# A change to a kernel

A Trainium2 kernel in raw Bass. Each change is traced through the code before it is run; then its result is given, and at the end why.

## The inputs

From the reference program:

~~~python
D_MODEL = 1024
BATCH = 1
SEQ = 1024
DEPTH = 2
DEC_BATCH = 8
DEC_SEQ = 8
PAST_LEN = 4096
PAGE_SIZE = 128
HEAD_DIM = 64
H_RET = 6
H_SB = 5
H_FOX = 5
D_RET = H_RET * HEAD_DIM
D_SB = H_SB * HEAD_DIM
D_FOX = H_FOX * HEAD_DIM
D_MIX = D_RET + D_SB + D_FOX
IN_WIDTHS = (D_RET, D_RET, D_RET, D_RET, D_SB, D_SB, D_SB, D_SB, D_FOX, D_FOX, D_FOX, D_FOX, H_FOX)
IN_COLS = 4 * D_MIX + H_FOX
PLE_DIM = 256
Q_BLOCK = 128
RET_CHUNK = 128
ROPE_BASE = 10000.0
EPS = 1e-6
kernel_name = "hymba_retention_stickbreak_fox_step"
F32 = jnp.float32
_drawn_inputs = setup_inputs
def setup_inputs(seed: int = 0) -> dict:
    key = jax.random.key(seed)
    ks = jax.random.split(key, 24)
    n_pages = PAST_LEN // PAGE_SIZE
    used = DEC_BATCH * n_pages
    n_pool = used + max(1, used // 4)
    perm = jax.random.permutation(ks[0], n_pool)
    page_table = perm[:used].reshape(DEC_BATCH, n_pages).astype(jnp.int32)
    nrm = jax.random.normal
    return {
        "x_prompt": nrm(ks[1], (BATCH, SEQ, D_MODEL), F32),
        "x_sample": nrm(ks[2], (DEC_BATCH, DEC_SEQ, D_MODEL), F32),
        "state_ret": 0.3 * nrm(ks[3], (DEPTH, DEC_BATCH, H_RET, HEAD_DIM, HEAD_DIM), F32),
        "cache_sb_k": nrm(ks[4], (DEPTH, n_pool, PAGE_SIZE, H_SB, HEAD_DIM), F32),
        "cache_sb_v": nrm(ks[5], (DEPTH, n_pool, PAGE_SIZE, H_SB, HEAD_DIM), F32),
        "cache_fox_k": nrm(ks[6], (DEPTH, n_pool, PAGE_SIZE, H_FOX, HEAD_DIM), F32),
        "cache_fox_v": nrm(ks[7], (DEPTH, n_pool, PAGE_SIZE, H_FOX, HEAD_DIM), F32),
        "cache_fox_logf": jax.nn.log_sigmoid(3.0 + nrm(ks[8], (DEPTH, n_pool, PAGE_SIZE, H_FOX), F32)),
        "page_table": page_table,
        "p_prompt": nrm(ks[9], (DEPTH, BATCH, SEQ, PLE_DIM), F32),
        "p_sample": nrm(ks[10], (DEPTH, DEC_BATCH, DEC_SEQ, PLE_DIM), F32),
        "g_norm": 1.0 + 0.05 * nrm(ks[11], (DEPTH, D_MODEL), F32),
        "w_in": nrm(ks[12], (DEPTH, D_MODEL, IN_COLS), F32) * D_MODEL ** -0.5,
        "b_f": jax.random.uniform(ks[13], (DEPTH, H_FOX), F32, 1.0, 5.0),
        "g_ret_gn": 1.0 + 0.05 * nrm(ks[14], (DEPTH, D_RET), F32),
        "g_fox_q": 1.0 + 0.05 * nrm(ks[15], (DEPTH, HEAD_DIM), F32),
        "g_fox_k": 1.0 + 0.05 * nrm(ks[16], (DEPTH, HEAD_DIM), F32),
        "w_out": nrm(ks[17], (DEPTH, D_MIX, D_MODEL), F32) * D_MIX ** -0.5,
        "w_pe": nrm(ks[18], (DEPTH, PLE_DIM, D_MODEL), F32) * PLE_DIM ** -0.5,
        "g_pe": 1.0 + 0.05 * nrm(ks[19], (DEPTH, D_MODEL), F32),
        "w_pg": nrm(ks[20], (DEPTH, D_MODEL, D_MODEL), F32) * D_MODEL ** -0.5,
    }
def setup_inputs(seed=0):
    import zlib
    import numpy as np
    out = dict(_drawn_inputs(seed))
    spreads = {}
    factors = {'cache_fox_logf': 3.857, 'g_ret_gn': 2.69, 'g_fox_q': 8.0, 'g_pe': 4.871}
    for name, (base, spread) in spreads.items():
        noise = np.random.default_rng([zlib.crc32(name.encode()), seed]).standard_normal(out[name].shape)
        drawn = base * np.exp(spread * noise) if base else spread * noise
        out[name] = __import__('jax').numpy.asarray(drawn.astype(out[name].dtype))
    for name, factor in factors.items():
        out[name] = (out[name] * factor).astype(out[name].dtype)
    return out
~~~

## The kernel

This version passes the check below. Parts that the changes do not touch are left out, as marked.

~~~python
from contextlib import ExitStack
import numpy as np
import concourse.bass as bass
from concourse import mybir
F32 = mybir.dt.float32
BF16 = mybir.dt.bfloat16
I32 = mybir.dt.int32
ALU = mybir.AluOpType
ACT = mybir.ActivationFunctionType
AX = mybir.AxisListType.X
P = 128
D = 1024
# ... lines 13 to 18 left out
SEQS, NEW = 8, 8
ROWS = SEQS * NEW
HD = 64
HR, HA = 6, 5
DR, DA = HR * HD, HA * HD
PAGES = 32
PAST = PAGES * P
PLE = 256
EPS = 1e-6
# ... lines 28 to 33 stand in the diff
SEG_NAMES = ["rq", "rk", "rv", "rg", "sv", "sg", "sq", "sk", "fg", "fq", "fk", "fv"]
IN_RET = ("sv", "sg")
SEG_COL = dict(rq=0, rk=DR, rv=2 * DR, rg=3 * DR, sq=4 * DR, sk=4 * DR + DA, sv=4 * DR + 2 * DA,
# ... lines 37 to 40 left out
ALL_SEGS = SEG_NAMES + ["out0", "out1", "pg0", "pe0", "pg1", "pe1"]
DVE_EVACUATES = {"rq", "rk", "rg", "sg", "fg", "out0", "out1", "pe0", "pe1"}
# ... lines 43 to 49 left out
def evac_count(seg, t):
    same = (seg in DVE_EVACUATES)
    before = [s for s in ALL_SEGS[:ALL_SEGS.index(seg)] if (s in DVE_EVACUATES) == same]
    return len(before) * TILES + t + 1
# ... lines 54 to 77 left out
def tables():
# ... lines 79 to 89 left out
    t = {}
    t["ident"] = np.eye(P)
    t["earlier"] = j < i
# ... lines 93 to 99 stand in the diff
    t["row_grow"] = np.exp((r[:, None] + 1.0 - P) * log_g)
    t["key_decay"] = np.exp((P - 1.0 - r[:, None]) * log_g) / 8
    t["row_grow_new"] = np.exp((k[:, None] + 1.0 - NEW) * log_g)
# ... lines 103 to 109 left out
    t["before"] = i < j
# ... lines 111 to 124 left out
SLOTS = 8
BY_ACT = 4
# ... lines 127 to 133 stand in the diff
    return b * len(engine_blocks) + sum(m <= n for m in engine_blocks)
def is_first(b):
    return isinstance(b, int) and b == 0
# ... lines 137 to 139 left out
        self.eng, self.sem, self.n, self.base = eng, sem, 0, 0
# ... lines 141 to 146 left out
def step_program(nc, x_prompt, x_sample, state_ret, cache_sb_k, cache_sb_v, cache_fox_k,
                 cache_fox_v, cache_fox_logf, page_table, p_prompt, p_sample, g_norm, w_in, b_f,
# ... lines 149 to 156 left out
    with ExitStack() as ctx:
        def sb(name, shape, dt=F32):
            return ctx.enter_context(nc.sbuf_tensor(name, shape, dt))
        def sem(name):
            return ctx.enter_context(nc.semaphore(name))
# ... lines 162 to 165 left out
        reset = sb("reset", [P, HI * SLOT], BF16)
        pages = sb("pages", [1, SEQS * PAGES], I32)
        page_rows = sb("page_rows", [P, 2], I32)
# ... lines 169 to 191 left out
        def const(name, *shape):
            at, n = places[name]
            return cut(C, at, *shape) if shape else C[:, at:at + n]
        ident = const("ident")
        ones = const("ones")
        cos_t, sin_t = const("cos", TILES, HD), const("sin", TILES, HD)
# ... lines 198 to 234 left out
        ringK = [spare[:, 0:PG8 * DA], branch[:, 0:PG8 * DA]]
        kT_d = [branch[:, PG8 * DA + n * 512:PG8 * DA + (n + 1) * 512] for n in range(5)] + \
            [spare[:, PG8 * DA + n * 512:PG8 * DA + (n + 1) * 512] for n in range(SLOTS - 5)]
        ringV = cut(branch, 2 * PG8 * DA, 2, PG8 * DA)
        at = 4 * PG8 * DA
        NZ = HI * SLOT
        zs = branch[:, at:at + NZ]
        soft = branch[:, at + NZ:at + 2 * NZ]
        later = branch[:, at + 2 * NZ:at + 3 * NZ]
# ... lines 244 to 249 left out
        forget = cut(work, 3904, HA, SEQS * PAGES)
        new_bias = cut(work, 5184, SEQS, HA, NEW)
        page_logf = cut(work, 4096, 2, P, HA)
        page_sum = cut(branch, 12800, 2, HA, P)
# ... lines 254 to 259 left out
        ps = ctx.enter_context(nc.psum_tensor("ps", [P, 8, 512], F32))
# ... lines 261 to 270 left out
        rows_in = sem("rows_in")
        rows_next = sem("rows_next")
        logf_in = [sem(f"logf_in{i}") for i in range(2)]
        stored = {k: sem(f"stored_{k}") for k in ("sb", "fox")}
        v_in = {k: [sem(f"v_in{i}_{k}") for i in range(2)] for k in ("sb", "fox")}
# ... lines 276 to 315 left out
        att_scores = {k: sem(f"att_scores_{k}") for k in ("sb", "fox")}
        att_first = {k: sem(f"att_first_{k}") for k in ("sb", "fox")}
        att_probs = {"sb": sem("att_probs_sb")}
# ... lines 319 to 322 left out
        att_turned = {k: sem(f"att_turned_{k}") for k in ("sb", "fox")}
        attT_ready = {k: sem(f"attT_ready_{k}") for k in ("sb", "fox")}
        att_out = {k: sem(f"att_out_{k}") for k in ("sb", "fox")}
        att_copied = {k: sem(f"att_copied_{k}") for k in ("sb", "fox")}
        att_back = {k: sem(f"att_back_{k}") for k in ("sb", "fox")}
        att_done = {k: sem(f"att_done_{k}") for k in ("sb", "fox")}
        steps_sem = sem("steps_sem")
        dec = {}
        other_kind = {"sb": ("fold_ready", "fold_out", "bias_ready", "den_ready"),
                      "fox": ("soft_act", "sum_ready", "expo_ready")}
        for k in ("sb", "fox"):
            dec[k] = {n: sem(f"{n}_{k}") for n in (
                "k0", "k1", "v_last0", "v_last1", "new_turned", "new_ready", "new_scored", "q_ready", "kt_ready",
                "kt_act", "kt_dve", "scores_done", "rows_out", "z_turned", "z_drained", "fold_ready", "fold_out", "bias_ready",
                "soft_in", "soft_act", "soft_ready", "sum_ready", "expo_ready", "probs_ready",
                "v_used", "pv_done", "last_summed", "o_emptied", "loaded", "den_ready")
                      if n not in other_kind[k]}
# ... lines 340 to 347 stand in the diff
        x_half_in = [sem(f"x_half_in{i}") for i in range(2)]
        p_in = sem("p_in")
# ... lines 350 to 362 left out
        KIND = {ATT_S: "sb", ATT_F: "fox", DEC_S: "sb", DEC_F: "fox"}
        CACHE = {"sb": (cache_sb_k, cache_sb_v), "fox": (cache_fox_k, cache_fox_v)}
# ... lines 365 to 375 left out
        def back_bank(kind, t):
            return 7 if kind == "sb" else 6 + t % 2
# ... lines 378 to 383 stand in the diff
        def bank2(first, n=1024):
            return ps[:, first:first + 2, :].rearrange("p b c -> p (b c)")[:, 0:n]
        block = ctx.enter_context(nc.Block())
        @block.sync
        def _(sp):
# ... lines 389 to 396 stand in the diff
                if users:
                    sp.wait_ge(proj_ready, TILES * (ALL_SEGS.index(users[-1]) + 1))
# ... lines 399 to 402 left out
                else:
                    n, c = 512, int(seg[-1])
                    src = {"ou": w_out, "pg": w_pg, "pe": w_pe}[seg[:2]][L, :, c * 512:(c + 1) * 512]
                    kc = PLE // P if seg[:2] == "pe" else KC
                sp.dma_start(W[W_OF[seg]][:, 0:kc, 0:n], src.rearrange("(k p) n -> p k n", p=P))\
                    .then_inc(w_loaded[W_OF[seg]], 16)
            def load_k(L, kind, b, g, pages_of_group=PG8):
                cache = CACHE[kind][0]
                s = dec[kind]
# ... lines 412 to 419 stand in the diff
                sp.wait_ge(proj_ready, TILES * (8 if kind == "sb" else 12))
                load_k(L, kind, 0, 0)
                if kind == "sb":
                    load_weights(L, "fq")
                sp.wait_ge(phase_sem, 4 * ((ATT_S if kind == "sb" else ATT_F) + 1))
                for g in range(1, GROUPS):
                    load_k(L, kind, 0, g, PG8 - BY_ACT)
                with sp.Fori(1, SEQS) as b:
                    for g in range(GROUPS):
                        load_k(L, kind, b, g)
# ... lines 430 to 437 stand in the diff
                sp.dma_start(decoded_rows[kind], decoded_dram[0 if kind == "sb" else 1])\
                    .then_inc(dec[kind]["loaded"], 16)
            def load_first(layer):
                sp.dma_start(W[0][:, :, 0:DR], w_in[layer, :, 0:DR].rearrange("(k p) n -> p k n", p=P))\
                    .then_inc(first_w, 16)
                sp.dma_start(gT[:, 0, :], g_norm[layer].rearrange("(k p) -> p k", p=P),
                             allow_slow_non_contiguous=True).then_inc(first_w, 16)
            load_first(0)
            with sp.Fori(0, DEPTH) as L:
                for dst, src in (
# ... lines 448 to 452 left out
                    sp.dma_start(dst, src, allow_slow_non_contiguous=True).then_inc(vec_loaded, 16)
                load_weights(L, "rk")
                for pr in range(QP):
                    sp.dma_start(s0[:, pr], state_ret[L, :, 2 * pr:2 * pr + 2].rearrange(
# ... lines 457 to 460 left out
                sp.wait_ge(phase_sem, 4 * (DEC_S + 1))
# ... lines 462 to 465 left out
                decode_loads(L, "fox")
                sp.wait_ge(phase_sem, 4 * (DEC_F + 1))
                load_weights(L, "out1")
                sp.dma_start(p_nat[:, 0:NT, :], p_prompt[L, 0].rearrange("(t p) c -> p t c", p=P))\
                    .then_inc(p_in, 16)
                sp.dma_start(p_nat[0:ROWS, SAMPLE, :], p_sample[L].rearrange("b s c -> (b s) c"))\
                    .then_inc(p_in, 16)
                sp.wait_ge(x_saved, 32 * (L + 1))
                for n in range(2 * TILES):
                    c, t = n // TILES, n % TILES
                    if n == 2:
                        load_decoded(L, "fox")
                    if n >= 2:
                        sp.wait_ge(emptied_dve, evac_count("out0", 0) + n - 2)
                    sp.dma_start(x_half[0:rows(t), n % 2, :], residual_dram[
# ... lines 481 to 486 left out
                sp.wait_ge(proj_ready, TILES * (ALL_SEGS.index("pg1") + 1))
                load_first(DEPTH - 1)
                sp.wait_ge(arrived, 4 * (L + 1))
                sp.sem_inc(last_sem, 1)
                sp.sem_clear(range(phase_sem.num, last_sem.num + 1))
                sp.sem_inc(layer_go, 1)
            sp.wait_ge(first_w, 32 * (DEPTH + 1))
        @block.gpsimd
        def _(pool):
# ... lines 496 to 501 left out
            nc.gpsimd.memset(reset[:].rearrange("p (r s) -> p r s", s=SLOT)[:, :, SLOT - 1:SLOT],
# ... lines 503 to 505 left out
                    .then_inc(x_in[i], 16)
            pool.dma_start(O[0:ROWS, SAMPLE, :], x_sample.rearrange("b s d -> (b s) d")).then_inc(x_in[-1], 16)
# ... lines 508 to 514 stand in the diff
                pool.dma_start(residual_dram[0:SEQ].rearrange("(t p) d -> p t d", p=P),
                               O[:, 0:NT, :]).then_inc(x_saved, 16)
                pool.dma_start(residual_dram[SEQ:SEQ + ROWS], O[0:ROWS, SAMPLE, :]).then_inc(x_saved, 16)
# ... lines 518 to 549 left out
                for u, (t, i, h) in enumerate(UNITS):
# ... lines 551 to 553 left out
                    pool.tensor_tensor(s[:, t * P:n], s[:, t * P:n], const("before"), ALU.mult).then_inc(att_cut, 1)
# ... lines 555 to 557 left out
                    pool.tensor_scalar(rests[u % 2][:, 0:n], s, -1.0, 1.0, ALU.mult, ALU.add).then_inc(att_rest, 1)
                phase_over(pool, ATT_S)
                def load_values(kind):
                    cache = CACHE[kind][1]
# ... lines 562 to 569 stand in the diff
                            load_group(b, g)
                    for g in range(2):
                        load_group(SEQS - 1, g)
# ... lines 573 to 605 left out
                for half in range(2):
                    pool.indirect_dma_start(
                        page_logf[:, half].rearrange("p s h -> p (s h)"), None,
                        cache_fox_logf.rearrange("l n s h -> (l n) (s h)"),
                        bass.IndirectOffsetOnAxis(page_rows[:, half:half + 1], 0)).then_inc(logf_in[half], 16)
                for half in range(2):
                    await_dma(logf_in[half], 16 * (L + 1))
                phase_over(pool, ATT_F)
                load_values("fox")
                phase_over(pool, DEC_F)
                decoded_store("fox")
                assert stores == STORES
                pool.tensor_scalar(page_rows[:], page_rows[:], n_pool, None, ALU.add).then_inc(rows_next, 1)
# ... lines 619 to 623 left out
        def _(pe):
            pe.wait_ge(consts_in, 32)
            pe.wait_ge(set_up, 3)
            def turn_normed(norm, t):
# ... lines 628 to 631 left out
                for k in range(KC):
                    ins = pe.transpose(ps[:, 6 + k // 4, (k % 4) * P:(k % 4) * P + R],
                                       scaled[0:R, m % 2, k * P:(k + 1) * P], ident[0:R, 0:R])
                ins.then_inc(norm_turned, 1)
            def turn_mixed(t):
# ... lines 637 to 641 left out
                for k in range(KC):
                    ins = pe.transpose(ps[:, 6 + k // 4, (k % 4) * P:(k % 4) * P + R],
                                       O[0:R, t, k * P:(k + 1) * P], ident[0:R, 0:R])
# ... lines 645 to 648 left out
            def segment_start(seg, t, L):
# ... lines 650 to 653 left out
                elif t == 0:
# ... lines 655 to 785 left out
            def attention(phase, L):
# ... lines 787 to 800 left out
                def turn(u):
# ... lines 802 to 806 left out
                    for j in range(t + 1):
                        ins = pe.transpose(ps[:, 4 + j // 4, (j % 4) * P:(j % 4 + 1) * P],
                                           src[:, u % 2, j * P:(j + 1) * P], ident)
                    ins.then_inc(att_turned[kind], 1)
                def weigh(u):
# ... lines 812 to 816 left out
                    elif c == 0 and kind == "fox" and i >= 2:
                        pe.wait_ge(att_done[kind], i - 1)
                    heads = [(a, 2 * c + a) for a in range(2) if 2 * c + a < HA]
                    for j in range(t + 1):
                        for a, hh in heads:
                            ins = pe.matmul(ps[a * HD:(a + 1) * HD, out_bank(kind, t), c * P:(c + 1) * P],
# ... lines 823 to 825 left out
                                            skip_group_check=True)
                    ins.then_inc(att_out[kind], 1)
                def back(t):
# ... lines 829 to 834 left out
                    for c in range(QP):
                        w = min(P, DA - c * P)
                        ins = pe.transpose(ps[:, back_bank(kind, t), c * P:c * P + w], att_oT[kind][0:w, c * P:(c + 1) * P],
                                           ident[0:w, 0:w])
# ... lines 839 to 860 left out
            def decode(phase, L):
# ... lines 862 to 864 left out
                for c, at in enumerate((0, 2 * HD, 4 * HD, HD, 3 * HD)):
                    pe.transpose(ps[:, 6, c * ROWS:(c + 1) * ROWS], q_new[:, at:at + P], ident[0:ROWS, 0:ROWS])
                for c in range(3):
                    w = min(P, DA - c * P)
                    ins = pe.transpose(ps[0:w, 7, c * ROWS:(c + 1) * ROWS], k_new[:, c * P:c * P + w],
                                       ident[0:ROWS, 0:ROWS])
                ins.then_inc(s["new_turned"], 1)
                def new_scores():
# ... lines 873 to 877 left out
                    if kind == "fox":
                        for half in range(2):
# ... lines 880 to 894 stand in the diff
                        if kk == 0:
                            pe.wait_ge(s[f"k{g % 2}"], PG8 * 16 * (b * 2 + g // 2 + 1))
                        if not is_first(b) or n >= 2:
# ... lines 898 to 900 left out
                        for m in range(4):
                            at = (5 * m + kk) * P
                            ins = pe.transpose(ps[:, n % 2, m * P:(m + 1) * P], ringK[g % 2][:, at:at + P],
                                               ident)
                        ins.then_inc(s["kt_ready"], 1)
                def score(b, g):
                    n = 5 * g + 4
                    pe.wait_ge(s["kt_act"], taken(ACT_BLOCKS, b, n))
                    if not is_first(b) or any(m <= n for m in DVE_BLOCKS):
                        pe.wait_ge(s["kt_dve"], taken(DVE_BLOCKS, b, n))
                    if g == 0:
# ... lines 912 to 919 stand in the diff
                        ins = pe.matmul(ps[q:q + 32, bank, :], q_now[:, kk, :], kT_d[(5 * g + kk) % SLOTS],
                                        start=True, stop=True, tile_position=(0, q), skip_group_check=True)
                    ins.then_inc(s["scores_done"], 1)
                def turn_rows(b, j):
# ... lines 924 to 930 stand in the diff
                                           z_rows[:, 2 if j == 4 else j % 2, m * P:(m + 1) * P], ident)
                    ins.then_inc(s["z_turned"], 1)
                def fold_first(b):
                    if kind == "fox":
                        pe.wait_ge(s["soft_in"], b + 1)
                        pe.transpose(ps[:, 6, 0:P], row_max[:], ident).then_inc(s["fold_ready"], 1)
# ... lines 937 to 948 stand in the diff
                                  stop=True).then_inc(s["bias_ready"], 1)
                def weigh(b, g):
# ... lines 951 to 956 left out
                    if isinstance(b, int) and b == SEQS - 1 and g >= 2:
                        values = ringK[g % 2]
                        pe.wait_ge(s[f"v_last{g % 2}"], PG8 * 16)
                    else:
                        values = ringV[:, g % 2]
                        pe.wait_ge(v_in[kind][g % 2], PG8 * 16 * (b * 2 + g // 2 + 1 + L * (SEQS * 2 - 1)))
                    for first in range(0, PG8, 4):
                        for four in PV_ROUNDS:
                            for a, (h, p) in enumerate(four):
                                c = (first + p) * DA + h * HD
                                ins = pe.matmul(out(h, a), pr[:, h, :, g * PG8 + first + p], values[:, c:c + HD],
                                                start=False, stop=False, tile_position=(0, 32 * a),
                                                skip_group_check=True)
# ... lines 970 to 972 left out
                    for h in range(HA):
                        ins = pe.matmul(out(h, h % 4), pr[0:ROWS, h, :, PAGES], v_new[:, h * HD:(h + 1) * HD],
                                        start=False, stop=True, tile_position=(0, 32 * (h % 4)),
                                        skip_group_check=True)
                    if kind == "fox":
                        pe.wait_ge(s["den_ready"], b + 1)
                        for h, a in [(0, 0), (1, 1), (2, 2), (3, 3), (4, 0), (4, 1), (4, 2), (4, 3)]:
                            q = 32 * a
                            ins = pe.matmul(ps[q:q + NEW, 4, P + h // 4:P + h // 4 + 1],
                                            small[:, 40 + h * NEW:40 + (h + 1) * NEW], ones[:, 0:1],
                                            start=True, stop=True, tile_position=(0, q),
                                            skip_group_check=True)
                    ins.then_inc(s["pv_done"], 1)
                def sequence(b, before=None, two_before=None):
                    turn_blocks(b, range(0, 5))
                    if before is not None:
                        fold_first(before)
# ... lines 990 to 992 left out
                    if two_before is not None:
                        weigh(two_before, 3)
                    score(b, 0)
# ... lines 996 to 1006 stand in the diff
                    if before is not None:
                        weigh(before, 0)
# ... lines 1009 to 1012 left out
                    if before is not None:
                        weigh(before, 1)
# ... lines 1015 to 1018 left out
                    if before is not None:
                        weigh(before, 2)
# ... lines 1021 to 1030 left out
                pe.matmul(ps[0:NEW, 0, :], const("by_row"), decoded[:, :, 1, :], start=True, stop=True)\
                    .then_inc(s["last_summed"], 1)
                phase_over(pe, phase)
            with pe.Fori(0, DEPTH) as L:
# ... lines 1035 to 1050 left out
                for t in range(TILES):
# ... lines 1052 to 1054 left out
                    for k in range(2):
                        ins = pe.transpose(ps[:, 3 + t % 2, k * P:k * P + R],
                                           p_nat[0:R, t, k * P:(k + 1) * P], ident[0:R, 0:R])
# ... lines 1058 to 1065 left out
        def _(act):
# ... lines 1067 to 1080 left out
            def turned_to(seg, t):
# ... lines 1082 to 1089 left out
                elif seg[0] == "r":
# ... lines 1091 to 1254 left out
            def decode(phase, L):
                kind = KIND[phase]
                s = dec[kind]
                def bring_keys(g):
                    if g >= 2:
# ... lines 1260 to 1267 stand in the diff
                        act.wait_ge(s["kt_ready"], b * BLOCKS + n + 1)
                        if n >= SLOTS:
                            act.wait_ge(s["scores_done"], b * GROUPS + (n - SLOTS) // 5 + 1)
                        elif not is_first(b):
                            act.wait_ge(s["scores_done"], b * GROUPS + (n - SLOTS + BLOCKS) // 5 + 1 - GROUPS)
                        act.activation(kT_d[n % SLOTS], ps[:, n % 2, :], ACT.Copy).then_inc(s["kt_act"], 1)
                def take_rows(b, j):
                    act.wait_ge(s["scores_done"], b * GROUPS + min(j, 3) + 1)
                    if not is_first(b) or 2 <= j < 4:
# ... lines 1277 to 1280 left out
                def soften(b):
                    if kind == "sb":
                        act.wait_ge(s["soft_in"], b + 1)
                        act.activation(soft, soft, ACT.Exp).then_inc(s["soft_act"], 1)
                        act.wait_ge(s["soft_act"], b * 2 + 1)
                        act.activation(soft, soft, ACT.Ln, bias=1.0).then_inc(s["soft_act"], 1)
                def exponentiate(b):
                    act.wait_ge(s["soft_ready"], b + 1)
                    act.wait_ge(s["o_emptied"], b + 1)
                    act.activation(probs, zs, ACT.Exp).then_inc(s["probs_ready"], 1)
                def sequence(b, before=None):
                    take_blocks(b, (0, 1))
                    if before is not None:
                        soften(before)
                    take_blocks(b, (4,))
                    if is_first(b):
# ... lines 1297 to 1300 left out
                    if is_first(b):
                        bring_keys(3)
                    take_blocks(b, (10, 12))
                    if before is not None:
                        exponentiate(before)
# ... lines 1306 to 1349 left out
        def _(dve):
# ... lines 1351 to 1353 left out
            def bc(ap, shape):
                return ap.unsqueeze(len(shape) - 1).broadcast_to(shape)
# ... lines 1356 to 1363 left out
            def normed(norm, t):
                m, R = norm * TILES + t, rows(t)
                dve.wait_ge(norm_turned, m + 1)
                dve.tensor_tensor(xT[:, :, t * P:t * P + R],
                                  bank2(6).rearrange("p (k n) -> p k n", k=KC)[:, :, 0:R],
                                  bc(gT[:, norm, :], [P, KC, R]), ALU.mult).then_inc(norm_out, 1)
# ... lines 1370 to 1382 left out
            def project(segs):
                for seg in segs:
# ... lines 1385 to 1388 left out
                    for t in range(TILES):
# ... lines 1390 to 1429 left out
                        elif seg in ("fq", "fk"):
# ... lines 1431 to 1434 left out
                            dve.tensor_reduce(small[0:R, 5:10], squares[0:R], AX, ALU.add).then_inc(head_sums, 1)
# ... lines 1436 to 1453 left out
                        elif seg[:3] == "out":
                            if seg == "out0" and t == 4:
                                gate_decoded("fox").then_inc(sample_mixed, 1)
# ... lines 1457 to 1470 left out
                        elif seg[:2] == "pe":
                            c = int(seg[-1])
                            dve.wait_ge(proj_ready, n + 1)
                            dve.wait_ge(emptied_act, evac_count("pg" + seg[-1], t))
# ... lines 1475 to 1491 left out
            def retention():
# ... lines 1493 to 1498 left out
                def mask(t):
# ... lines 1500 to 1504 left out
                    to = (masked_new[0:R] if new else masked[:, t % 2]).rearrange("p (c a) n -> p c a n", a=2)
                    for a in range(2):
                        src = ps[0:R, a, 0:QP * P].rearrange("p (c n) -> p c n", c=QP)[:, :, 0:R]
                        dve.tensor_tensor(to[:, :, a, :], src, upto, ALU.mult).then_inc(masked_r, 1)
# ... lines 1509 to 1527 left out
                def centre(t):
# ... lines 1529 to 1532 left out
                    for a in range(2):
                        out = ps[0:R, INNER_BANKS[a], 0:QP * HD].rearrange("p (c d) -> p c d", c=QP)
                        to = o.rearrange("p (c a) d -> p c a d", a=2)[:, :, a, :]
# ... lines 1536 to 1547 left out
                    dve.tensor_tensor(o, o, bc(small[0:R, 36:42], [R, HR, HD]), ALU.subtract).then_inc(centred_r, 1)
                def square_sums(t):
                    R = rows(t)
                    dve.wait_ge(squares_r, t + 1)
                    dve.tensor_reduce(small[0:R, 30:36], ret_sq[0:R], AX, ALU.add).then_inc(sums_r, 1)
# ... lines 1553 to 1562 left out
                def own_values(h):
                    if h >= 1:
                        dve.wait_ge(new_state_ready, h)
                    dve.tensor_tensor(v_seq, v_r[0:ROWS, SAMPLE, h * HD:(h + 1) * HD].unsqueeze(1).broadcast_to(
                        [ROWS, SEQS, HD]), bc(own, [ROWS, SEQS, HD]), ALU.mult).then_inc(v_seq_ready, 1)
                def own_cross(h):
                    dve.wait_ge(cross_ready, h + 1)
                    dve.tensor_tensor(cross, ps[0:ROWS, OWN_BANK, :].rearrange("p (b e) -> p b e", b=SEQS),
                                      bc(own, [ROWS, SEQS, HD]), ALU.mult).then_inc(cross_emptied, 1)
                    dve.wait_ge(cross_emptied, h + 1)
                    link(dve.tensor_reduce(cross_sum[:, h, :], cross.rearrange("p b e -> p e b"), AX, ALU.add))
                def own_state(h):
# ... lines 1575 to 1577 left out
                    dve.tensor_tensor(mine, mine, ps[q, OWN_BANK, :], ALU.add).then_inc(new_state_out, 1)
# ... lines 1579 to 1607 left out
            def attention(phase, L):
# ... lines 1609 to 1625 left out
                def largest(u):
# ... lines 1627 to 1630 left out
                    link(dve.tensor_tensor(diag, diag, const("after_neg"), ALU.add))
# ... lines 1632 to 1635 left out
                def finish(t):
# ... lines 1637 to 1640 left out
                    if kind == "fox":
                        link(dve.reciprocal(small[:, 60:65], small[:, 50 + (t % 2) * HA:50 + (t % 2 + 1) * HA]))
                        o3 = out.rearrange("p (h d) -> p h d", h=HA)
                        link(dve.tensor_tensor(o3, o3, bc(small[:, 60:65], [P, HA, HD]), ALU.mult))
                    dve.tensor_tensor(out, out, o, ALU.mult).then_inc(att_done[kind], 1)
                for u, (t, i, h) in enumerate(UNITS):
# ... lines 1647 to 1651 left out
                    if kind == "fox" and h == 4 and 1 <= i <= 2:
# ... lines 1653 to 1657 left out
            def page_sums(L, half):
                dve.wait_ge(logf_in[half], 16 * (L + 1))
                for h in range(HA):
                    x = page_logf[:, half, :, h][:, ::-1]
                    ins = dve.tensor_tensor_scan(page_sum[:, half, h, :][:, ::-1], ones, x, 0.0, ALU.mult,
                                                 ALU.add)
# ... lines 1664 to 1666 left out
                dve.wait_ge(page_ready, half + 1)
# ... lines 1668 to 1672 left out
            def forget_sums(L):
                for half in range(2):
                    dve.wait_ge(page_carry, half + 1)
                    link(dve.tensor_tensor(page_sum[:, half], page_sum[:, half],
                                           page_logf[:, half].rearrange("p s h -> p h s"), ALU.subtract))
# ... lines 1678 to 1686 stand in the diff
                link(dve.memset(qd, 0.0))
                link(dve.memset(kT_new, 0.0))
# ... lines 1689 to 1696 left out
                zr = zs.rearrange("p (r s) -> p r s", s=SLOT)
                z4 = zs.rearrange("p (h i s) -> p h i s", h=HA, i=NEW)
                new_rows = new_bias[0:ROWS].rearrange("p b h i -> p b (h i)")
                def prepare():
                    if kind == "fox":
                        forget_sums(L)
                    link(dve.memset(row_max[:], 0.0))
                    link(dve.memset(zr[ROWS:P, :, PAGES:SLOT], NEG))
                    neg = const("new_neg_" + kind, SEQS, NEW)[0:ROWS]
                    for h in range(HA):
                        link(dve.tensor_copy(new_bias[0:ROWS, :, h, :], neg))
                    if kind == "fox":
                        for h in range(HA):
                            link(dve.tensor_scalar(new_bias[0:ROWS, :, h, :], new_bias[0:ROWS, :, h, :],
                                                   neg_c[0:ROWS, SAMPLE, h:h + 1], None, ALU.add))
                    dve.wait_ge(s["new_scored"], 1)
                    new_z = ps[0:ROWS, 4, 0:3 * P].rearrange("p (c b x) -> p b c x", c=3, b=SEQS)
                    for c in range(3):
                        to = new_rows[:, :, 2 * NEW * c:min(HI, 2 * NEW * (c + 1))]
                        link(dve.tensor_tensor(to, to, new_z[:, :, c, 0:to.shape[2]], ALU.add))
# ... lines 1717 to 1719 left out
                    if kind == "fox":
# ... lines 1721 to 1725 left out
                def take_blocks(b, blocks):
                    for n in blocks:
# ... lines 1728 to 1730 left out
                        elif not is_first(b):
                            dve.wait_ge(s["scores_done"], b * GROUPS + (n - SLOTS + BLOCKS) // 5 + 1 - GROUPS)
                        dve.tensor_copy(kT_d[n % SLOTS], ps[:, n % 2, :]).then_inc(s["kt_dve"], 1)
                def drain(b, j):
                    dve.wait_ge(s["z_turned"], 5 * b + j + 1)
                    if j == 0 and not is_first(b):
                        dve.wait_ge(s["probs_ready"], b)
                    by_pair = zr[:, :, 0:PAGES].rearrange("p r (g m two) -> p g r m two", g=GROUPS, two=2)
# ... lines 1739 to 1750 left out
                def soften_first(b):
                    link(dve.tensor_copy(zr[0:ROWS, :, PAGES], new_rows[:, b]))
                    dve.wait_ge(s["z_drained"], 5 * b + 5)
                    if kind == "sb":
                        dve.scalar_tensor_tensor(soft, zs, -1.0, zs, ALU.mult, ALU.min).then_inc(s["soft_in"], 1)
                    else:
                        fb = forget[:, :, bass.ds(b * PAGES, PAGES)].unsqueeze(2).broadcast_to(
                            [P, HA, NEW, PAGES])
                        link(dve.tensor_tensor(z4[:, :, :, 0:PAGES], z4[:, :, :, 0:PAGES], fb, ALU.add))
                        dve.tensor_reduce(row_max[:, 0:HI], zr, AX, ALU.max).then_inc(s["soft_in"], 1)
                def soften(b):
                    if kind == "sb":
                        dve.wait_ge(s["soft_act"], 2 * b + 2)
# ... lines 1764 to 1769 stand in the diff
                        dve.tensor_scalar(small[0:HI, 120:120 + HI], ident[0:HI, 0:HI], small[0:HI, 180:181], None,
                                          ALU.mult).then_inc(s["fold_out"], 1)
# ... lines 1772 to 1779 stand in the diff
                            .then_inc(s["soft_ready"], 1)
                def denominators(b):
                    if kind == "fox":
                        dve.wait_ge(s["probs_ready"], b + 1)
                        dve.tensor_reduce(small[:, 40:40 + HI], probs.rearrange("p (r s) -> p r s", s=SLOT), AX,
                                          ALU.add).then_inc(s["den_ready"], 1)
                def take(b):
# ... lines 1787 to 1790 left out
                    else:
                        link(dve.reciprocal(small[:, 182:184], ps[:, 4, P:P + 2]))
                        link(dve.tensor_tensor(decoded[:, b], o, bc(small[:, 182:184], [P, 2, HD]), ALU.mult))
                    dve.memset(ps[:, 4, 0:P], 0.0).then_inc(s["o_emptied"], 1)
                def sequence(b, before=None, two_before=None):
                    queries(b, before is None)
                    take_blocks(b, (2, 3))
                    if before is None:
                        prepare()
                    else:
                        soften(before)
                    if two_before is not None:
                        take(two_before)
                    if before is not None:
                        exponents(before)
                    take_blocks(b, (11,))
                    drain(b, 0)
                    if before is not None:
                        denominators(before)
# ... lines 1810 to 1818 left out
                first = link.n - 2 * DECODE_STEPS[kind]
                with dve.Fori(2, SEQS) as b:
                    link.turn(b, DECODE_STEPS[kind], first)
                    sequence(b, b - 1, b - 2)
                    assert link.n == DECODE_STEPS[kind], (kind, link.n)
                link.turn(SEQS, DECODE_STEPS[kind], first)
# ... lines 1825 to 1860 left out
_INS = ["x_prompt", "x_sample", "state_ret", "cache_sb_k", "cache_sb_v", "cache_fox_k", "cache_fox_v",
        "cache_fox_logf", "page_table", "p_prompt", "p_sample", "g_norm", "w_in", "b_f", "g_ret_gn",
# ... lines 1863 to 1887 left out
~~~

## The check

Each version is built for the chip and then run in the instruction-level simulator with its race detector on. The run must end, and the outputs must be finite and agree with the reference within bounds. A version can fail by a data race, a semaphore race, a deadlock, NaN or inf, wrong values, a read of memory that it has not written, or a refusal by the build. The simulator fills memory that was never written with NaN and refuses most reads of bytes that still belong to an earlier tile.

## Change 1, to the kernel above

~~~diff
--- before.py
+++ after.py
@@ -28,6 +28,8 @@
 NEG = -1e30
 PG8 = 8
 GROUPS = PAGES // PG8
+QUAD = 4
+QUADS = PAGES // QUAD
 HI = HA * NEW
 SLOT = PAGES + 1
 QP = HR // 2
@@ -93,7 +95,8 @@
     t["negones"] = -np.ones((P, P))
     t["ones"] = np.ones((P, P))
     t["neg_upto"] = -1.0 * (j <= i)
-    t["later_page"] = (j // PAGES == i // PAGES) & (j > i)
+    page_of = QUAD * (r % QUADS) + r // 32
+    t["later_page"] = (j // QUADS % 4 == i // QUADS % 4) & (page_of[:, None] > page_of[None, :])
     t["neg_upto_new"] = (-1.0 * ((j // NEW == i // NEW) & (j <= i)))[:, :ROWS]
     t["cos"] = np.concatenate([np.cos(ang), np.cos(ang)], -1)
     t["sin"] = np.concatenate([-np.sin(ang), np.sin(ang)], -1)
@@ -127,7 +130,8 @@
 DVE_BLOCKS = (2, 3, 11, 13, 15, 17, 19)
 PV_ROUNDS = [[(0, 0), (1, 0), (2, 0), (3, 0)], [(4, 0), (1, 1), (2, 1), (3, 1)], [(0, 1), (4, 1), (2, 2), (3, 2)],
              [(0, 2), (1, 2), (4, 2), (3, 3)], [(0, 3), (1, 3), (2, 3), (4, 3)]]
-DECODE_STEPS = {"sb": 3, "fox": 5}
+DECODE_STEPS = {"sb": 5, "fox": 5}
+OTHERS = 144
 def taken(engine_blocks, b, n):
     if n < 0:
         b, n = b - 1, n + BLOCKS
@@ -340,8 +344,6 @@
         page_ready = sem("page_ready")
         page_carry = sem("page_carry")
         forget_part = sem("forget_part")
-        forget_turned = sem("forget_turned")
-        forget_ready = sem("forget_ready")
         mixed_turned = sem("mixed_turned")
         sample_mixed = sem("sample_mixed")
         mixed_out = sem("mixed_out")
@@ -378,6 +380,10 @@
         def weighed(u):
             t, i, h = UNITS[u]
             return QP * i + h // 2 + 1
+        def page_place(ring, p):
+            return ring[32 * (p % QUAD):32 * (p % QUAD + 1), p // QUAD * QUAD * DA:(p // QUAD + 1) * QUAD * DA]
+        def page_of(cache, L, pg):
+            return cache[L, bass.ds(pg, 1)].rearrange("a (s r) h d -> s (a r h d)", r=QUAD)
         def page_numbers(engine, at, n):
             span = pages[0:1, at:at + n] if isinstance(at, int) else pages[0:1, bass.ds(at, n)]
             return nc.values_load_multi_w_load_instructions(span, engines=[engine])[1]
@@ -389,8 +395,10 @@
             sp.dma_start(O[:, 0, :], x_prompt[0, 0:P]).then_inc(x_in[0], 16)
             sp.dma_start(C[:], consts).then_inc(consts_in, 16)
             sp.dma_start(pages[:], page_table.rearrange("b p -> (b p)").unsqueeze(0)).then_inc(consts_in, 16)
-            sp.dma_start(page_rows[:], page_table.rearrange("(a b) p -> (b p) a", a=2),
-                         allow_slow_non_contiguous=True).then_inc(rows_in, 16)
+            by_quad = page_table.rearrange("(x b) (q a) -> a b q x", x=2, a=QUAD)
+            for a in range(QUAD):
+                sp.dma_start(page_rows[32 * a:32 * (a + 1), :], by_quad[a],
+                             allow_slow_non_contiguous=True).then_inc(rows_in, 16)
             sp.wait_ge(consts_in, 32)
             def load_weights(L, seg):
                 users = same_buffer(seg)
@@ -412,8 +420,7 @@
                 if not (isinstance(b, int) and 4 * b + g < 2):
                     sp.wait_ge(s["kt_ready"], b * 20 + 5 * (g - 1))
                 for p, pg in enumerate(page_numbers(mybir.EngineType.SP, b * PAGES + g * PG8, pages_of_group)):
-                    sp.dma_start(ringK[g % 2][:, p * DA:(p + 1) * DA],
-                                 cache[L, bass.ds(pg, 1)].rearrange("a s h d -> s (a h d)"))\
+                    sp.dma_start(page_place(ringK[g % 2], p), page_of(cache, L, pg))\
                         .then_inc(s[f"k{g % 2}"], 16)
             def decode_loads(L, kind):
                 s = dec[kind]
@@ -430,8 +437,7 @@
                 for g in range(2, GROUPS):
                     sp.wait_ge(s["kt_ready"], (SEQS - 1) * BLOCKS + 5 * (g + 1))
                     for p, pg in enumerate(page_numbers(mybir.EngineType.SP, (SEQS - 1) * PAGES + g * PG8, PG8)):
-                        sp.dma_start(ringK[g % 2][:, p * DA:(p + 1) * DA],
-                                     CACHE[kind][1][L, bass.ds(pg, 1)].rearrange("a s h d -> s (a h d)"))\
+                        sp.dma_start(page_place(ringK[g % 2], p), page_of(CACHE[kind][1], L, pg))\
                             .then_inc(s[f"v_last{g % 2}"], 16)
             def load_decoded(L, kind):
                 sp.wait_ge(stored[kind], 16 * HA * (L + 1))
@@ -508,7 +514,7 @@
             pool.wait_ge(consts_in, 32)
             for arrived_x in x_in:
                 pool.wait_ge(arrived_x, 16)
-            pool.wait_ge(rows_in, 16)
+            pool.wait_ge(rows_in, 16 * QUAD)
             pool.sem_inc(rows_next, 1)
             with pool.Fori(0, DEPTH) as L:
                 stores = 0
@@ -562,8 +568,7 @@
                     def load_group(b, g):
                         await_dma(dec[kind]["v_used"], b * GROUPS + g + 1)
                         for p, pg in enumerate(page_numbers(mybir.EngineType.Pool, b * PAGES + g * PG8, PG8)):
-                            pool.dma_start(ringV[:, g % 2, p * DA:(p + 1) * DA],
-                                           cache[L, bass.ds(pg, 1)].rearrange("a s h d -> s (a h d)"))\
+                            pool.dma_start(page_place(ringV[:, g % 2], p), page_of(cache, L, pg))\
                                 .then_inc(v_in[kind][g % 2], 16)
                     with pool.Fori(0, SEQS - 1) as b:
                         for g in range(GROUPS):
@@ -880,15 +885,6 @@
                             pe.wait_ge(page_ready, half + 1)
                             pe.matmul(ps[:, 6 + half, 0:HA], const("later_page"), page_sum[:, half, :, 0],
                                       start=True, stop=True).then_inc(page_carry, 1)
-                def turn_forget():
-                    for h in range(HA):
-                        pe.wait_ge(forget_part, 2)
-                        if h >= 2:
-                            pe.wait_ge(forget_ready, h - 1)
-                        for half in range(2):
-                            ins = pe.transpose(ps[:, 6 + h % 2, half * P:(half + 1) * P], page_sum[:, half, h, :],
-                                               ident)
-                        ins.then_inc(forget_turned, 1)
                 def turn_blocks(b, blocks):
                     for n in blocks:
                         g, kk = n // 5, n % 5
@@ -912,8 +908,6 @@
                         pe.wait_ge(s["q_ready"], b + 1)
                     if not is_first(b) or g >= 2:
                         pe.wait_ge(s["rows_out"], 5 * b + g - (1 if g >= 2 else 0) if g else 5 * b)
-                    if g == 1 and not is_first(b):
-                        pe.wait_ge(s["soft_ready"], b)
                     for kk in range(5):
                         bank = 3 if kk == 4 else (5 if g % 2 else 2)
                         q = 32 * (g if kk == 4 else kk)
@@ -924,7 +918,7 @@
                     pe.wait_ge(s["rows_out"], 5 * b + j + 1)
                     if j >= 2:
                         pe.wait_ge(s["z_drained"], 5 * b + j - 1)
-                    elif not is_first(b):
+                    elif not is_first(b) and kind == "fox":
                         pe.wait_ge(s["soft_ready"], b)
                     for m in range(4):
                         ins = pe.transpose(ps[:, 6 + j % 2, m * P:(m + 1) * P],
@@ -937,12 +931,11 @@
                 def fold(b):
                     if kind == "sb":
                         pe.wait_ge(s["sum_ready"], b + 1)
-                        for c in range(3):
-                            cols = slice(c * 440, c * 440 + 440)
-                            pe.matmul(ps[:, 5 + c, 0:440], const("earlier"), soft[:, cols], start=True, stop=False)
-                            ins = pe.matmul(ps[:, 5 + c, 0:440], const("negones"), later[:, cols], start=False,
-                                            stop=True)
-                        ins.then_inc(s["expo_ready"], 1)
+                        quads = later.rearrange("p (r s) -> p r s", s=SLOT)[:, :, 0:SLOT:QUAD]
+                        out = ps[:, 4, OTHERS:OTHERS + HI * (QUADS + 1)].rearrange("p (r q) -> p r q", r=HI)
+                        pe.matmul(out, const("before"), quads, start=True, stop=False, skip_group_check=True)
+                        pe.matmul(out[:, :, 0:QUADS], const("earlier"), quads[:, :, 1:], start=False, stop=True,
+                                  skip_group_check=True).then_inc(s["expo_ready"], 1)
                     else:
                         pe.wait_ge(s["fold_out"], b + 1)
                         pe.matmul(ps[:, 6, P:P + HI], ones[0:HI, :], small[0:HI, 120:120 + HI], start=True,
@@ -996,11 +989,7 @@
                     turn_blocks(b, range(8, 10))
                     if before is not None:
                         fold(before)
-                    elif kind == "fox":
-                        turn_forget()
                     turn_blocks(b, range(10, 13))
-                    if before is None and kind == "fox":
-                        pe.wait_ge(forget_ready, HA)
                     turn_rows(b, 0)
                     score(b, 1)
                     turn_blocks(b, range(13, 15))
@@ -1260,8 +1249,7 @@
                         act.wait_ge(s["kt_ready"], 5 * (g - 1))
                     numbers = page_numbers(mybir.EngineType.Activation, g * PG8 + PG8 - BY_ACT, BY_ACT)
                     for p, pg in enumerate(numbers, PG8 - BY_ACT):
-                        nc.scalar.dma_start(ringK[g % 2][:, p * DA:(p + 1) * DA],
-                                            CACHE[kind][0][L, bass.ds(pg, 1)].rearrange("a s h d -> s (a h d)"))\
+                        nc.scalar.dma_start(page_place(ringK[g % 2], p), page_of(CACHE[kind][0], L, pg))\
                             .then_inc(s[f"k{g % 2}"], 16)
                 def take_blocks(b, blocks):
                     for n in blocks:
@@ -1678,9 +1666,13 @@
                     dve.tensor_tensor(page_sum[:, half], page_sum[:, half],
                                       bc(ps[:, 6 + half, 0:HA], [P, HA, P]), ALU.add).then_inc(forget_part, 1)
             def turned_forget():
-                for h in range(HA):
-                    dve.wait_ge(forget_turned, h + 1)
-                    dve.tensor_copy(forget[:, h, :], ps[:, 6 + h % 2, 0:2 * P]).then_inc(forget_ready, 1)
+                dve.wait_ge(forget_part, 2)
+                for half in range(2):
+                    for h in range(HA):
+                        rows_of = page_sum[:, half, h, :].rearrange("p (s r) -> p r s", r=QUAD)
+                        to = forget[:, h, half * P:(half + 1) * P].rearrange("p (j r) -> p r j", r=QUAD)
+                        for k in range(QUAD):
+                            link(dve.transpose(to[:, k, :], rows_of[:, k, :]))
             def decode(phase, L):
                 kind = KIND[phase]
                 s = dec[kind]
@@ -1764,6 +1756,8 @@
                         link(dve.scalar_tensor_tensor(soft, zs, 0.0, soft, ALU.max, ALU.add))
                         dve.tensor_tensor_scan(later[:, ::-1], reset[:, ::-1], soft[:, ::-1], 0.0, ALU.mult,
                                                ALU.add).then_inc(s["sum_ready"], 1)
+                        dve.wait_ge(s["sum_ready"], b + 1)
+                        link(dve.tensor_tensor(zs, zs, later, ALU.subtract))
                     else:
                         dve.wait_ge(s["fold_ready"], b + 1)
                         link(dve.tensor_reduce(small[0:HI, 180:181], ps[0:HI, 6, 0:P], AX, ALU.max, negate=True))
@@ -1772,8 +1766,11 @@
                 def exponents(b):
                     if kind == "sb":
                         dve.wait_ge(s["expo_ready"], b + 1)
-                        z3 = zs.rearrange("p (c n) -> p c n", c=3)
-                        dve.tensor_tensor(z3, z3, ps[:, 5:8, 0:440], ALU.add).then_inc(s["soft_ready"], 1)
+                        others = ps[:, 4, OTHERS:OTHERS + HI * (QUADS + 1)].rearrange("p (r q) -> p r q", r=HI)
+                        zq = zr[:, :, 0:PAGES].rearrange("p r (q k) -> p r q k", k=QUAD)
+                        link(dve.tensor_tensor(zq, zq, bc(others[:, :, 0:QUADS], [P, HI, QUADS, QUAD]), ALU.subtract))
+                        dve.tensor_tensor(zr[:, :, PAGES], zr[:, :, PAGES], others[:, :, QUADS], ALU.subtract)\
+                            .then_inc(s["soft_ready"], 1)
                     else:
                         dve.wait_ge(s["bias_ready"], b + 1)
                         dve.tensor_tensor(zr, zr, bc(ps[:, 6, P:P + HI], [P, HI, SLOT]), ALU.add)\
~~~

### Trace

1. The hunks in order.
- Constants: `QUAD = 4` and `QUADS = 8` are added.
- Tables: `later_page` is rebuilt.
- `DECODE_STEPS["sb"]` goes from 3 to 5, and `OTHERS = 144` is added.
- Semaphores `forget_turned` and `forget_ready` are deleted.
- `page_place` and `page_of` are added.
- `page_rows` is loaded by 4 DMAs, and `rows_in` is awaited at 64.
- Four K/V loads into `ringK` and `ringV` use the new layout.
- PE: `turn_forget` is removed (banks 6, 7), the `soft_ready` wait in `score` g==1 is removed, and the one in `turn_rows` is kept for fox only. The sb `fold` moves from banks 5-7 to bank 4 columns 144:504. The `forget_ready` wait goes.
- DVE: `turned_forget` uses DVE transposes, sb `soften` subtracts `later`, and `exponents` reads bank 4.

2. Page layout. `page_place` puts page p at partitions 32*(p%4) to +31, columns (p//4)*4*DA to +4*DA. `page_of` gives partition s the tokens 4s+r. For p=0 the columns are 0:1280 on partitions 0-31. For p=7 they are 1280:2560 on partitions 96-127. Column slot 4q+r on partition 32a+s is therefore page 4q+a, token 4s+r. SP loads p=0..3 and ACT loads p=4..7, each a whole quad. K and V share the mapping, so `pr[..., g*8+first+p]` pairs with column `(first+p)*DA`. This closes.

3. Stick-breaking sum. In a quad the token order is partition first, then r. The needed sum for (q,m,r) is `later[m,4q+r]`, plus `later[k,4q]` over k>m, plus `later[k,4(q+1)]` over k<m. `before` is i<j; since `s` is masked to keep earlier keys, j is the row and i the column, so as lhsT it selects k>m. `earlier` selects k<m. `0:SLOT:QUAD` gives slots 0,4,..,32, nine columns. 40*9=360 columns end at 504, inside 512. The new slot 32 gets only the k>m term plus its own `later`. The arithmetic agrees.

4. Forget tables. `by_quad[a]` fills partition 32a+8b+q, column x, with page 4q+a of sequence 4x+b. In `later_page`, r%8 is q, r//32 is a and r//8%4 is b: right. The 32x32 transpose sends page row 32a+j, token 4s+k to partition 32a+s, column half*128+4j+k. With j=8b+q that is (4x+b)*32+4q+k, the column `exponents` and `soften_first` expect. The operands are SBUF and 32-blocked, as the Trainium skill's Vector page describes for this transpose. One open point: the DMA source is [4,8,2] against a [32,2] target. The element counts and order match, and b and q strides (32, 4 with 8 steps) merge, but whether the builder demands equal shapes is not shown.

5. Link counts. sb gains one link in `soften` and one in `exponents`, 3+2=5. Fox steps do not change, since `turned_forget` belongs to the first-time preparation. `rows_in` receives 4*16=64. These close.

6. Removed `forget_ready` wait. Which PSUM reads did it cover? `forget_sums` on DVE reads `bc(ps[:, 6 + half, 0:HA], ...)`, banks 6 and 7, inside `prepare()` of sequence 0. The next PE writer of bank 6 is `turn_rows(0, 0)`, into `ps[:, 6 + j % 2, m * P:(m + 1) * P]`, which includes columns 0:5. Before, PE waited for `forget_part` 2 and `forget_ready` 5 first.

7. What is left before `turn_rows(0,0)` for fox? It waits `rows_out` 1. `j >= 2` is false and `not is_first(b)` is false, so `z_drained` and `soft_ready` are not awaited. `rows_out` needs scores of group 0. `score(0,0)` waits `kt_dve` at taken(DVE,0,4)=2 and `q_ready` 1. DVE runs `queries`, `take_blocks(b, (2, 3))`, then `prepare()`, so both are met before `forget_sums` reads bank 6. Blocks 10 to 12 need the buffers of blocks 8 to 10, all taken by ACT; DVE block 11, which follows `prepare()`, is first needed by block 13, after `turn_rows(b, 0)`. The carry matmuls only precede the DVE read. ACT's `take_rows` waits `scores_done`; its lines 1277-1280 and ACT's 1297-1300 are left out. Nothing printed makes PE follow the DVE read of `ps[:, 6, 0:5]`. The same bytes are read by DVE and overwritten by PE unordered.

8. Bank 7 is the neighbouring case. `turn_rows(0,1)` comes after `turn_blocks(13..14)`, whose block 13 needs block 11 taken. DVE takes 11 after `prepare()`, so bank 7 is ordered.

9. The sb `fold` in bank 4. Does its start=True spoil the pv sum? `weigh(two_before, 3)` ends that sum before `fold(before)`, and `weigh(before, 0)` begins after. Cleared bits make the first write overwrite, later ones add, per quadrant and column. The values are fine.

10. Who else uses bank 4 then? DVE order is `soften(before)`, `take(two_before)`, `exponents(before)`. `soften` raises `sum_ready`, which frees `fold(before)` on PE. `take` reads bank 4 columns 0:128 and then runs `dve.memset(ps[:, 4, 0:P], 0.0)`. At sequence 2: `sum_ready` 2 releases `fold(1)`, writing bank 4 columns 144:504 on all quadrants, while `take(0)` reads and clears columns 0:128. Between `weigh(0,3)` and `fold(1)` PE waits on kT copies, `q_ready` and `rows_out`, none of which follows `take(0)`. ACT's `o_emptied` wait sits in `exponentiate`, after blocks 10 and 12. The Trainium skill's PSUM page says PE writing and VectorE accessing one bank and quadrant collide even at disjoint columns. The conflict stands for sequences 2 onward.

11. The other removed waits. `score` g==1 writes bank 5, which `exponents` no longer reads, so that one closes. `turn_rows` for sb writes bank 6 or 7, likewise no longer read by `exponents`; `zs` reuse is still held by `drain` waiting `probs_ready`. `exponents` reading bank 4 precedes `weigh(before,0)` through `soft_ready` and the exponentials.

12. Weighing. Layout and algebra hold. Two orderings are missing: sb `fold` against `take` in bank 4, met in the first stick-breaking decode, and the fox `turn_rows(0,0)` against `forget_sums` on bank 6, overlapping bytes. A build refusal over the page-row DMA shapes is possible but unsupported by the lines. The forecast is an unordered PSUM access, a data race.

Verdict before the run: it fails with a data race (chance of passing: 7 in 100).

### Result

The version failed with a data race.

~~~text
PsumBankConflict: PSUM bank conflict (core 0): DVE READ(ps) and the earlier PE WRITE(ps) both use PSUM bank 4, partitions 0-31, and nothing orders them: the earlier instruction is PE instruction #1989 and engine DVE is only synchronized with PE instructions through #1974.
Prior Instruction I-5645 :  PE Matmult out=[dt.float32@ps_set+2192:[[4096, 128], [9, 40], [1, 8]]] in=[dt.float32@branch_set+12884:[[15520, 128], [33, 40], [4, 8]], dt.float32@C_set+128:[[2606, 128], [1, 128]]] start_tensor_calc=False stop_tensor_calc=True tile_size=(128, 128) tile_position=(0, 0)  update:S[expo_ready_sb]++1
Current Instruction I-11937 : DVE TensorCopy out=[dt.float32@work_set:R[DVE_tmp_11946][[5504, 128], [1, 128]]] in=[dt.float32@ps_set+2048:[[4096, 128], [1, 128]]]  update:S[steps_sem]++1
~~~

## Trying a fix

Step 10 found it: PE #1989 is `fold`'s second matmul, bank 4 from column 144 (2192); DVE's copy at 2048 is `take`'s read, synchronized only through #1974. PE must await `o_emptied`. Step 7's unprinted-message sibling on bank 6 needs `forget_part`.

~~~diff
--- before.py
+++ after.py
@@ -932,4 +932,5 @@
                     if kind == "sb":
                         pe.wait_ge(s["sum_ready"], b + 1)
+                        pe.wait_ge(s["o_emptied"], b + 1)
                         quads = later.rearrange("p (r s) -> p r s", s=SLOT)[:, :, 0:SLOT:QUAD]
                         out = ps[:, 4, OTHERS:OTHERS + HI * (QUADS + 1)].rearrange("p (r q) -> p r q", r=HI)
@@ -991,4 +992,6 @@
                         fold(before)
                     turn_blocks(b, range(10, 13))
+                    if before is None and kind == "fox":
+                        pe.wait_ge(forget_part, 2)
                     turn_rows(b, 0)
                     score(b, 1)
~~~

`o_emptied` reaches b + 1 after `take(b - 1)`, the count that `exponentiate(b)` already awaits, so `fold(b)` follows the read and memset. `take` needs only the earlier `weigh`, hence no cycle in the printed sequence. `forget_part` at 2 puts `turn_rows(0, 0)` behind both carry reads. The left-out closing sequence is the main risk: `exponents` before `take` there would deadlock. Fox decode, not yet reached, may also hide a fault. Chance of passing: 77 in 100.

The patched version passed the check.

The run bears out the cause: with both waits in, no conflict is reported, which the chip was not asked to confirm. The patch cures the fault and keeps the change whole. It gives up the overlap of `fold(before)`, and of the PE work behind it, with `take(two_before)`. That `prepare` supplies the first `o_emptied` count, and what `take` waits for, are guesses at left-out lines. No run tested the `forget_part` wait alone.

## Why change 1 failed

The rule comes from the Trainium skill's PSUM page: two engines may not use one bank and quadrant at the same time, whichever columns they touch. Before the change, stick-breaking `fold` wrote banks 5 to 7, so `take` in bank 4 had no bank in common with it. The second fault is a lost wait: PE may not overwrite bank 6 before DVE has read the carry there, which `turn_forget`, waiting for `forget_part`, had secured. On a chip. The PSUM page reports a hardware error and mostly wrong read data for such a collision, so a chip would be harmed whenever the two accesses overlap in time.

The trace in hindsight. The forecast was right, and step 10 decided it. Two side remarks go too far. Step 2 says SP loads p=0..3 and ACT p=4..7, but that split holds only for key groups 1 to 3 of sequence 0: `load_k(L, kind, 0, 0)` and the `Fori(1, SEQS)` loop load all eight pages on SP, and the values are never split. Step 4 says `exponents` expects the `forget` column, but only `soften_first` reads `forget` in the printed lines. Neither touches the forecast. The copy in `take` is left out, so step 10's read of columns 0:128 is confirmed by the message. Step 5's place for `turned_forget`, step 7's buffer waits for blocks 10 to 12 and step 8's place for `turn_rows(0,1)` rest on left-out lines. Step 4's doubt about the [4,8,2] source is settled: the version built and ran. The second fault, `forget_sums` reading bank 6 against `turn_rows(0, 0)`, was never reported by a run, and that no other wait orders the two rests in part on left-out lines; the patched version does not have it, because it adds `pe.wait_ge(forget_part, 2)`.

To carry over. When a matmul result moves into a PSUM bank that another engine still reads or writes, check ordering for the whole bank and quadrant, not just the columns. When a removed block carried waits, check which later write to its banks they had held back.
